# A change to a kernel

A Trainium2 kernel in Tile. Each change is traced through the code before it is run; then its result is given, and at the end why.

## The inputs

From the reference program:

~~~python
D_MODEL = 2048
BATCH = 1
SEQ = 256
DEPTH = 2
HEAD_DIM = 128
ROPE_THETA = 10000.0
Q_BLK = 128
NSA_HEADS = 8
NSA_KV_HEADS = 2
NSA_GROUP = NSA_HEADS // NSA_KV_HEADS
CMP_LEN = 32
CMP_STRIDE = 16
SEL_LEN = 64
SEL_TOPK = 16
WIN = 512
SEL_FORCE = 1.0e4
SB_HEADS = 8
DIFF_HEADS = 8
LAMBDA_STD = 0.1
N_EVEN = (DEPTH + 1) // 2
N_ODD = DEPTH // 2
DEEPNORM_ALPHA = (2.0 * DEPTH) ** 0.25
DEEPNORM_BETA = (8.0 * DEPTH) ** -0.25
LN_EPS = 1e-5
RMS_EPS = 1e-5
A_Q = NSA_HEADS * HEAD_DIM
A_KV = NSA_KV_HEADS * HEAD_DIM
A_GATES = 3 * NSA_HEADS
B_W = SB_HEADS * HEAD_DIM
EVEN_SIZES = (A_Q, A_KV, A_KV, A_KV, A_KV, A_KV, A_KV, A_GATES, A_Q, B_W, B_W, B_W, B_W)
EVEN_IN = A_Q + 6 * A_KV + A_GATES + A_Q + 4 * B_W
EVEN_OUT = A_Q + B_W
C_W = DIFF_HEADS * 2 * HEAD_DIM
ODD_SIZES = (C_W, C_W, C_W, C_W)
ODD_IN = 4 * C_W
ODD_OUT = C_W
kernel_name = 'hybrid_nsa_stickbreak_diffattn_deepnorm'
_drawn_inputs = setup_inputs
def setup_inputs(seed: int = 0) -> dict:
    key = jax.random.key(seed)
    k = jax.random.split(key, 24)
    nrm = lambda kk, shape, sc: jax.random.normal(kk, shape, jnp.float32) * sc
    d = HEAD_DIM
    return {
        'x': nrm(k[0], (BATCH, SEQ, D_MODEL), 1.0),
        'ev_w_in': nrm(k[1], (N_EVEN, D_MODEL, EVEN_IN), D_MODEL ** -0.5),
        'ev_pe_k': nrm(k[2], (N_EVEN, CMP_LEN, d), 0.1),
        'ev_pe_v': nrm(k[3], (N_EVEN, CMP_LEN, d), 0.1),
        'ev_w1_k': nrm(k[4], (N_EVEN, CMP_LEN * d, d), (CMP_LEN * d) ** -0.5),
        'ev_w2_k': nrm(k[5], (N_EVEN, d, d), d ** -0.5),
        'ev_w1_v': nrm(k[6], (N_EVEN, CMP_LEN * d, d), (CMP_LEN * d) ** -0.5),
        'ev_w2_v': nrm(k[7], (N_EVEN, d, d), d ** -0.5),
        'ev_w_out': nrm(k[8], (N_EVEN, EVEN_OUT, D_MODEL), EVEN_OUT ** -0.5 * DEEPNORM_BETA),
        'ev_ln_g': 1.0 + nrm(k[9], (N_EVEN, D_MODEL), 0.02),
        'ev_ln_b': nrm(k[10], (N_EVEN, D_MODEL), 0.02),
        'od_w_in': nrm(k[11], (N_ODD, D_MODEL, ODD_IN), D_MODEL ** -0.5),
        'od_lq1': nrm(k[12], (N_ODD, d), LAMBDA_STD),
        'od_lk1': nrm(k[13], (N_ODD, d), LAMBDA_STD),
        'od_lq2': nrm(k[14], (N_ODD, d), LAMBDA_STD),
        'od_lk2': nrm(k[15], (N_ODD, d), LAMBDA_STD),
        'od_gn_g': 1.0 + nrm(k[16], (N_ODD, DIFF_HEADS * 2 * d), 0.02),
        'od_w_out': nrm(k[17], (N_ODD, ODD_OUT, D_MODEL), ODD_OUT ** -0.5 * DEEPNORM_BETA),
        'od_ln_g': 1.0 + nrm(k[18], (N_ODD, D_MODEL), 0.02),
        'od_ln_b': nrm(k[19], (N_ODD, D_MODEL), 0.02),
    }
def setup_inputs(seed=0):
    import zlib
    import numpy as np
    out = dict(_drawn_inputs(seed))
    spreads = {}
    factors = {'ev_pe_k': 8.0,
     'ev_pe_v': 8.0,
     'ev_w1_k': 7.295,
     'ev_w2_k': 7.713,
     'ev_ln_g': 2.714,
     'od_lq1': 3.571,
     'od_lk1': 3.935,
     'od_lq2': 5.347,
     'od_lk2': 5.36,
     'od_gn_g': 8.0,
     'od_ln_g': 2.843,
     'od_ln_b': 2.913}
    for name, (base, spread) in spreads.items():
        noise = np.random.default_rng([zlib.crc32(name.encode()), seed]).standard_normal(out[name].shape)
        drawn = base * np.exp(spread * noise) if base else spread * noise
        out[name] = __import__('jax').numpy.asarray(drawn.astype(out[name].dtype))
    for name, factor in factors.items():
        out[name] = (out[name] * factor).astype(out[name].dtype)
    return out
~~~

## The kernel

This version passes the check below.

~~~python
import math
from contextlib import ExitStack
import numpy as np
import concourse.bass as bass
import concourse.tile as tile
from concourse import mybir
from concourse._compat import with_exitstack
F32 = mybir.dt.float32
F32R = mybir.dt.float32r
AF = mybir.ActivationFunctionType
ALU = mybir.AluOpType
P = 128
SEQ = 256
DM = 2048
NK = DM // P
HD = 128
NT = SEQ // P
SCALE = HD ** -0.5
BIG = 1.0e30
ALPHA = 4.0 ** 0.25
LN_EPS = 1e-5
RMS_EPS = 1e-5
LAMBDA_INIT = 0.8 - 0.6 * math.exp(-0.3)
NCMP = 15
STACK = 64 + NCMP
N_WARM = 9
LIMIT = 2
_SIZES = (1024, 256, 256, 256, 256, 256, 256, 24, 1024, 1024, 1024, 1024, 1024)
_NAMES = ("qa", "kc", "vc", "ks", "vs", "kw", "vw", "ga", "gate_a", "qb", "kb", "vb", "gate_b")
_OFF = dict(zip(_NAMES, np.cumsum((0,) + _SIZES[:-1]).tolist()))
EV_WS = (["kc", "vc", "ks", "kw"], "qa", "qb", "kb", "gate_a", "gate_b")
EV_XS_W = 390
_CW = (("cosq", 256), ("sinq", 256), ("cosk", 256), ("sink", 256), ("mpos", 256), ("mneg", 256),
       ("mcmp", 30), ("rowv", 2), ("ident", 128))
_CO = {}
_o = 0
for _n, _w in _CW:
    _CO[_n] = (_o, _w)
    _o += _w
NCST = _o
def _constants():
    pos = np.arange(SEQ, dtype=np.float32)
    inv = np.float32(10000.0) ** (-np.arange(0, HD, 2, dtype=np.float32) / np.float32(HD))
    ang = (pos[:, None] * inv[None, :]).astype(np.float32)
    cos = np.cos(ang).T.astype(np.float32)
    sin = np.sin(ang).T.astype(np.float32)
    c = np.zeros((P, NCST), np.float32)
    def put(name, a):
        o, w = _CO[name]
        c[:, o:o + w] = a
    cc = np.concatenate([cos, cos], 0)
    ss = np.concatenate([sin, -sin], 0)
    put("cosq", cc * np.float32(-SCALE))
    put("sinq", ss * np.float32(-SCALE))
    put("cosk", cc)
    put("sink", ss)
    q = np.arange(P)[:, None]
    k = np.arange(P)[None, :]
    z = np.zeros((P, P), np.float32)
    put("mpos", np.concatenate([z, np.where(k > q, BIG, 0.0)], 1))
    put("mneg", np.concatenate([z, np.where(k >= q, -BIG, 0.0)], 1))
    t = np.arange(SEQ).reshape(NT, P).T[:, :, None]
    n = np.arange(NCMP)[None, None, :]
    put("mcmp", np.where(16 * n + 31 > t, BIG, 0.0).reshape(P, 30))
    put("rowv", np.where(t[:, :, 0] >= 31, 1.0, 0.0))
    put("ident", np.eye(P))
    return c
@with_exitstack
def hybrid_trunk(ctx: ExitStack, tc: tile.TileContext, a):
    nc = tc.nc
    PS = bass.MemoryType.PSUM
    cpool = ctx.enter_context(tc.tile_pool(name="cpool", bufs=1))
    wpool = ctx.enter_context(tc.tile_pool(name="wpool", bufs=1))
    upool = ctx.enter_context(tc.tile_pool(name="upool", bufs=1))
    work = ctx.enter_context(tc.tile_pool(name="work", bufs=1))
    small = ctx.enter_context(tc.tile_pool(name="small", bufs=4))
    pp = ctx.enter_context(tc.tile_pool(name="pp", bufs=1, space=PS))
    NU = 28
    NW = 12
    def unit(name, shape, dt=F32):
        return upool.tile([P] + list(shape), dt, tag="unit", bufs=NU, name=name)
    def wk(name, shape, parts=P, dt=F32):
        return work.tile([parts] + list(shape), dt, tag="w", bufs=NW, name=name)
    def acc(name):
        return pp.tile([P, 512], F32, tag="acc", bufs=4, name=name)
    def ps_s(name):
        return pp.tile([P, 512], F32, tag="m", bufs=4, name=name)
    def ps_t(name):
        return pp.tile([P, 512], F32, tag="m", bufs=4, name=name)
    def ps_o(name):
        return pp.tile([P, 512], F32, tag="m", bufs=4, name=name)
    zero = cpool.tile([P, 512], mybir.dt.bfloat16, name="zero")
    nc.vector.memset(zero, 0.0)
    idle = ps_o("idle")
    for _ in range(N_WARM):
        nc.tensor.matmul(idle, zero[:, :P], zero, start=True, stop=True)
    def split(h, l, src):
        nc.scalar.copy(h, src)
        nc.vector.tensor_sub(l, src, h.bitcast(F32))
    def mm3(o, lhs, rhs, start, stop):
        (ah, al), (bh, bl) = lhs, rhs
        nc.tensor.matmul(o, ah, bh, start=start, stop=False, skip_group_check=True)
        nc.tensor.matmul(o, ah, bl, start=False, stop=False, skip_group_check=True)
        nc.tensor.matmul(o, al, bh, start=False, stop=stop, skip_group_check=True)
    def raw_tile(n):
        return wpool.tile([P, 2048], F32, tag="wr", bufs=3, name="wr")[:, :n]
    def part(name, n):
        return wpool.tile([P, 1024], F32R, tag=name, bufs=4, name=name)[:, :n]
    def unit_part(name, n):
        return unit(name, [1024], F32R)[:, :n]
    def load_split(src, n, alloc=part, pieces=None, m=1):
        raw = raw_tile(n)
        if not pieces:
            nc.sync.dma_start(raw, src)
        out = []
        for s in range(2):
            h, l = alloc("wh", n // 2), alloc("wl", n // 2)
            w = n // 2 // m
            for j in range(m):
                d = slice((m * s + j) * w, (m * s + j + 1) * w)
                if pieces:
                    pieces(m * s + j)
                    nc.sync.dma_start(raw[:, d], src[:, d])
                split(h[:, j * w:(j + 1) * w], l[:, j * w:(j + 1) * w], raw[:, d])
            out.append((h, l))
        return out
    staged = []
    def tick():
        for g in staged[:LIMIT]:
            if next(g, g) is g:
                staged.remove(g)
    def drain():
        while staged:
            tick()
    def ws_block(src, ps, xx, low_first):
        parts = load_split(src.rearrange("p k c -> p (k c)"), 2048)
        h, l = ([z.rearrange("p (k c) -> p k c", c=P) for z in zs] for zs in zip(*parts))
        runs = [(h, ps, slice(0, 2 * SEQ)), (l, ps[:, :SEQ], slice(0, SEQ))]
        if low_first:
            runs.reverse()
        for r, (w, o, cs) in enumerate(runs):
            for k in range(NK):
                nc.tensor.matmul(o, w[k // 8][:, k % 8], xx(k)[:, cs], start=(r + k == 0), stop=(r == 1 and k == NK - 1),
                                 skip_group_check=True)
    def ws_pair(src, i, name, xx):
        out = wk("wsum", [2, SEQ])
        for c in range(2):
            ps = acc(f"{name}{c}")
            ws_block(src[i + c], ps, xx, c == 1)
            nc.scalar.copy(out[:, c], ps[:, SEQ:])
            nc.vector.tensor_add(out[:, c], out[:, c], ps[:, :SEQ])
            tick()
        return out
    def xs_parts(src, w, kc, alloc=part, pieces=None, m=1):
        return load_split(src[:, 4 * kc:4 * kc + 4, :].rearrange("p k c -> p (k c)"), 4 * w, alloc, pieces, m)
    def xs_mm(o, t, parts, half, k0, w, xh, xl, start, stop, c0=0):
        h, l = (p.rearrange("p (k c) -> p k c", c=w) for p in parts[half])
        s = slice(t * P, (t + 1) * P)
        cs = slice(c0, c0 + o.shape[1])
        for j in range(2):
            k = k0 + 2 * half + j
            nc.tensor.matmul(o, xh(k)[:, s], h[:, j, cs], start=(start and j == 0), stop=False)
            nc.tensor.matmul(o, xh(k)[:, s], l[:, j, cs], start=False, stop=False)
            nc.tensor.matmul(o, xl(k)[:, s], h[:, j, cs], start=False, stop=(stop and j == 1))
    def xs_group(src, w, name, xh, xl):
        ps = [acc(f"{name}{t}") for t in range(NT)]
        for kc in range(4):
            parts = xs_parts(src, w, kc)
            for t, half in [(t, half) for t in range(NT) for half in range(2)]:
                xs_mm(ps[t][:, :w], t, parts, half, 4 * kc, w, xh, xl, kc + half == 0, kc + half == 4)
            tick()
        return ps
    def xs_apart(src, name, xh, xl, in_units, orders, ready, n_last=1, m=1):
        parts = [None] * 4
        for t in range(NT):
            n = n_last if t == NT - 1 else 1
            for c in range(n):
                w = 512 // n
                ps = acc(f"{name}{t}{c}")
                for i, kc in enumerate(orders[t]):
                    if parts[kc] is None:
                        parts[kc] = xs_parts(src, 512, kc, unit_part if kc in in_units else part, m=m)
                    for half in range(2):
                        xs_mm(ps[:, :w], t, parts[kc], half, 4 * kc, 512, xh, xl, i + half == 0, i + half == 4, c * w)
                    tick()
                ready(t, c * w, ps[:, :w])
    cst = cpool.tile([P, NCST], F32, name="cst")
    sml = cpool.tile([P, 112], F32, name="sml")
    def C(name):
        o, w = _CO[name]
        return cst[:, o:o + w]
    def new_lhs(name):
        return [unit(f"{name}{i}", [2, 2, SEQ], F32R) for i in range(8)]
    def lhs_of(parts):
        return [lambda k, j=j: parts[k // 2][:, k % 2, j, :] for j in range(2)]
    def both_of(parts):
        return lambda k: parts[k // 2][:, k % 2].rearrange("p j t -> p (j t)")
    def two(parts, j, i):
        return parts[i][:, :, j, :]
    xT = new_lhs("xT")
    xh, xl = lhs_of(xT)
    xx = both_of(xT)
    xraw = [unit("xraw", [4, SEQ]) for _ in range(4)]
    def load_x(i, k, n):
        nc.sync.dma_start(xraw[i][:, k:k + n], a["xT"][:, 4 * i + k:4 * i + k + n, :])
    def split_x(i, k, n):
        xr = xraw[i][:, k:k + n]
        m = min(n, 2)
        for j in range(0, n, m):
            u, b = divmod(4 * i + k + j, 2)
            split(two(xT, 0, u)[:, b:b + m], two(xT, 1, u)[:, b:b + m], xr[:, j:j + m])
    def first_groups(srcs, w):
        ps = [[acc(f"ev0_{t}") for t in range(NT)], [ps_o(f"ev1_{t}") for t in range(NT)]]
        for kc in range(4):
            n = 1 if kc == 0 else 2
            raws = [raw_tile(4 * w) for _ in srcs]
            for k0 in range(0, 4, n):
                load_x(kc, k0, n)
                if k0 % 2 == 0:
                    hl = [(part("wh", 2 * w), part("wl", 2 * w)) for _ in srcs]
                for g, src in enumerate(srcs):
                    begin = kc + k0 + g == 0
                    (nc.scalar if begin else nc.sync).dma_start(
                        raws[g][:, k0 * w:(k0 + n) * w],
                        src[:, 4 * kc + k0:4 * kc + k0 + n, :].rearrange("p k c -> p (k c)"))
                    if begin:
                        nc.scalar.preload_act_table_set("natural_log_exp_and_others")
                split_x(kc, k0, n)
                for g in range(len(srcs)):
                    h, l = (z[:, (k0 % 2) * w:(k0 % 2 + n) * w] for z in hl[g])
                    split(h, l, raws[g][:, k0 * w:(k0 + n) * w])
                    for t in range(NT):
                        s = slice(t * P, (t + 1) * P)
                        for j in range(n):
                            k = 4 * kc + k0 + j
                            o, cs = ps[g][t][:, :w], slice(j * w, (j + 1) * w)
                            nc.tensor.matmul(o, xh(k)[:, s], h[:, cs], start=(k == 0), stop=False)
                            nc.tensor.matmul(o, xh(k)[:, s], l[:, cs], start=False, stop=False)
                            nc.tensor.matmul(o, xl(k)[:, s], h[:, cs], start=False, stop=(k == NK - 1))
        return ps
    first = first_groups([a["ev_xs"][0], a["ev_xs"][1]], EV_XS_W)
    ident = C("ident")
    rst1 = cpool.tile([P, 2, 256], F32, name="rst1")
    rst0 = cpool.tile([P, 2, 128], F32, name="rst0")
    for r in (rst1, rst0):
        nc.gpsimd.memset(r, 1.0)
        nc.gpsimd.memset(r[:, :, r.shape[2] - 1:], 0.0)
    rst = (rst0, rst1)
    nlam = cpool.tile([P, 1], F32, name="nlam")
    gn1 = cpool.tile([P, NK], F32, name="gn1")
    def load_constants():
        nc.sync.dma_start(cst, a["cst"])
        nc.sync.dma_start(sml, a["sml"])
        lqk = wk("lqk", [4, HD])
        nc.sync.dma_start(lqk, bass.AP(tensor=a["lqk"].tensor, offset=a["lqk"].offset, ap=[[0, P], [HD, 4], [1, HD]]))
        lsum = cpool.tile([P, 4], F32, name="lsum")
        ljunk = wk("ljunk", [HD])
        for i in range(2):
            nc.vector.scalar_tensor_tensor(ljunk, lqk[:, 2 * i], 1.0, lqk[:, 2 * i + 1], op0=ALU.mult, op1=ALU.mult,
                                           accum_out=lsum[:, i:i + 1])
        nc.scalar.activation(lsum[:, 2:4], lsum[:, 0:2], AF.Exp)
        nc.vector.scalar_tensor_tensor(nlam, lsum[:, 3:4], LAMBDA_INIT, lsum[:, 2:3], op0=ALU.subtract, op1=ALU.subtract)
        nc.vector.tensor_scalar(gn1, sml[:, 64:80], 1.0 - LAMBDA_INIT, None, op0=ALU.mult)
    def rope(ps, cos, sin, out):
        t1 = wk("rope1", [2, SEQ])
        t2 = wk("rope2", [2, SEQ])
        bc = lambda x: x[:, None, :].to_broadcast([x.shape[0], 2, SEQ])
        nc.vector.tensor_mul(t1, ps, bc(cos))
        nc.vector.tensor_mul(t2[0:64], ps[64:128], bc(sin[64:128]))
        nc.vector.tensor_mul(t2[64:128], ps[0:64], bc(sin[0:64]))
        nc.vector.tensor_add(out, t1, t2)
    def log_sigmoid_parts(g, w, tag):
        e = wk(tag, [512])[:, :w]
        nc.scalar.activation(e, g, AF.Abs)
        nc.scalar.activation(e, e, AF.Exp, scale=-1.0)
        nc.scalar.activation(e, e, AF.Ln, bias=1.0)
        return e
    def sigmoid_from(g, w):
        e = log_sigmoid_parts(g, w, "sg_e")
        nc.vector.scalar_tensor_tensor(e, g, 0.0, e, op0=ALU.min, op1=ALU.subtract)
        nc.scalar.activation(e, e, AF.Exp)
        return e
    def silu(g, w):
        e = sigmoid_from(g, w)
        s = wk("silu", [512])[:, :w]
        nc.vector.tensor_mul(s, e, g)
        return s
    def rsqrt(out, v, n, name):
        y = small.tile([P, n], F32, name=name + "y")
        u = small.tile([P, n], F32, name=name + "u")
        nc.scalar.activation(y, v, AF.Ln)
        nc.scalar.activation(y, y, AF.Exp, scale=-0.5)
        nc.vector.tensor_mul(u, y, y)
        nc.vector.tensor_mul(u, u, v)
        nc.vector.tensor_scalar(u, u, -0.5, 1.5, op0=ALU.mult, op1=ALU.add)
        nc.vector.tensor_mul(out, u, y)
    def softmax_rows(ps, n, mask, name):
        sm = wk(name, [2, 256])
        st = small.tile([P, 6], F32, name=name + "st")
        for c in range(2):
            nc.vector.tensor_tensor_reduce(out=sm[:, c, :n], in0=ps[:, c, :], in1=mask[:, 256 - n:], op0=ALU.add,
                                           op1=ALU.min, scale=1.0, scalar=3.0e38, accum_out=st[:, c:c + 1])
        for c in range(2):
            nc.scalar.activation(sm[:, c, :n], sm[:, c, :n], AF.Exp, scale=-1.0, bias=st[:, c:c + 1],
                                 accum_out=st[:, 2 + c:3 + c])
        nc.vector.reciprocal(st[:, 4:6], st[:, 2:4])
        return sm, st[:, 4:6]
    def transposed(p, t, ps):
        for k in range(t + 1):
            o = (t + k) * P
            nc.tensor.transpose(ps[:, o:o + P], p[:, k * P:(k + 1) * P], ident)
    def add_pv(o, v, pT, start, stop):
        nc.tensor.matmul(o, v(0), pT[:, 0:256], start=start, stop=False, skip_group_check=True)
        nc.tensor.matmul(o[:, P:], v(1), pT[:, 256:384], start=False, stop=stop, skip_group_check=True)
    ws, xs = a["ev_ws"], a["ev_xs"]
    vsw = [unit(f"vsw{i}", [NT, 512], F32R) for i in range(2)]
    vb = [unit(f"vb{i}", [NT, 512]) for i in range(2)]
    gat = cpool.tile([P, NT, 24], F32, name="gat")
    for g in range(4):
        if g == 2:
            load_constants()
        ps = first[g] if g < 2 else xs_group(xs[g], EV_XS_W, f"ev{g}_", xh, xl)
        for t in range(NT):
            if g == 0:
                s = sigmoid_from(ps[t][:, :24], 24)
                nc.vector.tensor_copy(gat[:, t], s)
            c0 = 24 if g == 0 else 0
            while c0 < EV_XS_W:
                d = EV_XS_W * g + c0 - 24
                n = min(EV_XS_W - c0, 512 - d % 512)
                dst = slice(d % 512, d % 512 + n)
                if d < 512:
                    split(vsw[0][:, t, dst], vsw[1][:, t, dst], ps[t][:, c0:c0 + n])
                else:
                    nc.scalar.copy(vb[d // 512 - 1][:, t, dst], ps[t][:, c0:c0 + n])
                c0 += n
    gv = gat.rearrange("p t (h b) -> p t h b", b=3)
    gcmp = cpool.tile([P, NT, 8], F32, name="gcmp")
    nc.vector.tensor_mul(gcmp, gv[:, :, :, 0], C("rowv")[:, :, None].to_broadcast([P, NT, 8]))
    kvT = unit("kvT", [2, 2, SEQ])
    for i in range(2):
        ps = ws_pair(ws, 2 * i, f"kc{i}", xx)
        nc.scalar.copy(kvT[:, i], ps)
    kr = [unit(f"kr{i}", [2, 2, SEQ], F32R) for i in range(2)]
    for i in range(2):
        ps = ws_pair(ws, 4 + 2 * i, f"kr{i}", xx)
        k = wk("kr", [2, SEQ])
        rope(ps, C("cosk"), C("sink"), k)
        split(kr[0][:, :, i, :], kr[1][:, :, i, :], k)
    kcmpT = cpool.tile([P, 2, NCMP], F32, name="kcmpT")
    vcmp = cpool.tile([STACK, 2, HD], F32R, name="vcmp")
    pcTs = unit("pcT", [2, 2 * SEQ], F32R)
    pcT = [pcTs[:STACK, j] for j in range(2)]
    for z in (vcmp.rearrange("p h n -> p (h n)"), *pcT):
        nc.vector.tensor_copy(z, zero[:STACK, :z.shape[1]])
    made = set()
    def compress(i):
        blk = unit("blk", [32, 30])
        base = kvT[:, i, 0, 0:1]
        src = bass.AP(tensor=base.tensor, offset=base.offset,
                      ap=[list(base.ap[0]), [1, 32], [SEQ, 2], [16, NCMP]])
        pe = sml[:, 32 * i:32 * i + 32]
        nc.vector.tensor_add(blk.rearrange("p l (h n) -> p l h n", h=2), src,
                             pe[:, :, None, None].to_broadcast([P, 32, 2, NCMP]))
        w1s = []
        def load_w1(c):
            w1s.append([unit("w1", [8, HD]) for _ in range(2)])
            for j in range(2):
                nc.sync.dma_start(w1s[c][j], a["w1"][i, :, 16 * c + 8 * j:16 * c + 8 * j + 8, :])
        yield
        load_w1(0)
        yield
        load_w1(1)
        ps = ps_s("cmp1")
        for c, w1 in enumerate(w1s):
            for l2 in range(16):
                l = 16 * c + l2
                j = l % 4
                nc.tensor.matmul(ps[32 * j:32 * j + 30, :HD], blk[:, l, :], w1[l2 // 8][:, l2 % 8, :],
                                 start=(l < 4), stop=(l >= 28), skip_group_check=True)
        hs = wk("cmph", [HD])
        h4 = wk("cmph4", [4, HD], 30)
        for j in range(4):
            nc.vector.tensor_copy(h4[:, j], ps[32 * j:32 * j + 30, :HD])
        nc.vector.tensor_add(h4[:, 0:2], h4[:, 0:2], h4[:, 2:4])
        nc.vector.tensor_add(h4[:, 0], h4[:, 0], h4[:, 1])
        e = h4[:, 2]
        nc.scalar.activation(e, h4[:, 0], AF.Abs)
        nc.scalar.activation(e, e, AF.Exp, scale=-1.0)
        nc.scalar.activation(e, e, AF.Ln, bias=1.0)
        nc.vector.scalar_tensor_tensor(e, h4[:, 0], 0.0, e, op0=ALU.min, op1=ALU.subtract)
        nc.scalar.activation(e, e, AF.Exp)
        nc.vector.tensor_mul(hs[:30], h4[:, 0], e)
        for _ in range(2):
            yield
        pt = ps_t("cmpt")
        nc.tensor.transpose(pt[:, :30], hs[:30], ident[:30, :30])
        hT = wk("cmphT", [30])
        nc.vector.tensor_copy(hT, pt[:, :30])
        w2 = wk("w2", [HD])
        nc.sync.dma_start(w2, a["w2"][i])
        yield
        ps2 = ps_s("cmp2")
        if i == 0:
            nc.tensor.matmul(ps2[:, :30], w2, hT, start=True, stop=True)
            nc.vector.tensor_copy(kcmpT.rearrange("p h n -> p (h n)"), ps2[:, :30])
        else:
            for h in range(2):
                nc.tensor.matmul(ps2[:NCMP, h * HD:(h + 1) * HD], hT[:, h * NCMP:(h + 1) * NCMP], w2,
                                 start=True, stop=True)
            v = vcmp.rearrange("p h n -> p (h n)")
            split(v[0:NCMP], v[64:64 + NCMP], ps2[:NCMP, :256])
            nc.scalar.copy(v[32:32 + NCMP], ps2[:NCMP, :256])
        made.add(i)
    oT = new_lhs("oT")
    hold = {}
    def held(i):
        if i // 2 not in hold:
            hold[i // 2] = unit("hold", [4, SEQ])
        return hold[i // 2][:, 2 * (i % 2):2 * (i % 2) + 2]
    def nsa_proj(i):
        ps = ws_pair(ws, 8 + 2 * i, f"qa{i}", xx)
        qc = wk("qc", [2, SEQ])
        nc.scalar.activation(qc, ps, AF.Copy, scale=-SCALE)
        qr = wk("qr", [2, SEQ])
        rope(ps, C("cosq"), C("sinq"), qr)
        qs = unit("qs", [2, 2, SEQ], F32R)
        split(qs[:, 0], qs[:, 1], qr)
        return qc, qs
    def nsa_attn(i, qc, qs):
        while 0 not in made:
            yield
        kv = i // 2
        sc = ps_s("sc")
        scv = sc[:, :60].rearrange("p (h t n) -> p h t n", h=2, t=NT)
        for h in range(2):
            for t in range(NT):
                nc.tensor.matmul(scv[:, h, t, :], qc[:, h, t * P:(t + 1) * P], kcmpT[:, kv, :], start=True, stop=True)
        pc = small.tile([P, 4, NCMP], F32, name="pc", bufs=2)
        stc = small.tile([P, 12], F32, name="stc")
        m2 = C("mcmp")[:, None, :].to_broadcast([P, 2, 30])
        nc.vector.tensor_add(pc.rearrange("p (h t) n -> p h (t n)", h=2), sc[:, :60].rearrange("p (h x) -> p h x", h=2), m2)
        bc4 = lambda x: x[:, :, None].to_broadcast([P, 4, NCMP])
        nc.vector.tensor_reduce(stc[:, 0:4], pc, op=ALU.min, axis=mybir.AxisListType.X)
        nc.vector.tensor_sub(pc, pc, bc4(stc[:, 0:4]))
        nc.scalar.activation(pc, pc, AF.Exp, scale=-1.0)
        nc.vector.tensor_reduce(stc[:, 4:8], pc, op=ALU.add, axis=mybir.AxisListType.X)
        nc.vector.reciprocal(stc[:, 8:12], stc[:, 4:8])
        nc.vector.tensor_mul(stc[:, 8:12].rearrange("p (h t) -> p h t", h=2),
                             stc[:, 8:12].rearrange("p (h t) -> p h t", h=2),
                             gcmp[:, :, 2 * i:2 * i + 2].rearrange("p t h -> p h t"))
        nc.vector.tensor_mul(pc, pc, bc4(stc[:, 8:12]))
        def scores(h):
            hh = 2 * i + h
            out = []
            for t in range(NT):
                n = (t + 1) * P
                s = ps_s("ss")[:, :2 * n].rearrange("p (b n) -> p b n", b=2)
                mm3(s, [qs[:, j, h, t * P:(t + 1) * P] for j in range(2)], [z[:, kv, :, :n] for z in kr], True, True)
                p, r = softmax_rows(s, n, C("mpos"), "sm")
                nc.vector.tensor_mul(r, r, gv[:, t, hh, 1:3])
                for b in range(2):
                    nc.vector.tensor_scalar(p[:, b, :n], p[:, b, :n], r[:, b:b + 1], None, op0=ALU.mult)
                out.append(p)
            return out
        def turned(h, p):
            p0, p1 = ps_t("pT0").rearrange("p (b q) -> p b q", b=2), ps_t("pT1")[:, :256].rearrange("p (b q) -> p b q", b=2)
            for b in range(2):
                nc.tensor.transpose(p0[:, b, :P], p[0][:, b, :P], ident)
                nc.tensor.transpose(p0[:, b, P:], p[1][:, b, :P], ident)
                nc.tensor.transpose(p1[:, b], p[1][:, b, P:], ident)
            split(pk0[0][:, :, h], pk0[1][:, :, h], p0)
            split(pk1[0][:, :, h], pk1[1][:, :, h], p1)
        p0 = scores(0)
        yield
        yield
        tc_ = ps_t("tcmp")
        for x in range(4):
            nc.tensor.transpose(tc_[:NCMP, x * P:(x + 1) * P], pc[:, x, :], ident)
        pT = pcT[i % 2]
        split(pT[0:NCMP], pT[32:32 + NCMP], tc_[:NCMP, :])
        nc.scalar.copy(pT[64:64 + NCMP], tc_[:NCMP, :])
        pk0 = [unit(f"pk0{j}", [2, 2, SEQ], F32R) for j in range(2)]
        pk1 = [wk(f"pk1{j}", [2, 2, P], P, F32R) for j in range(2)]
        turned(0, p0)
        p1 = scores(1)
        yield
        yield
        turned(1, p1)
        yield
        while 1 not in made:
            yield
        po = ps_o("po")
        late = po.rearrange("p (h t) -> p h t", h=2)[:, :, P:]
        v = lambda k, b: [z[:, k, b * 256 + kv * HD:b * 256 + (kv + 1) * HD] for z in vsw]
        for b in range(2):
            mm3(po, v(0, b), [z[:, b].rearrange("p h q -> p (h q)") for z in pk0], b == 0, False)
            mm3(late, v(1, b), [z[:, b] for z in pk1], False, False)
        nc.tensor.matmul(po, vcmp[:, kv], pT, start=False, stop=True, skip_group_check=True)
        po = po.rearrange("p (h t) -> p h t", h=2)
        nc.scalar.copy(held(i), po)
    def sb_proj(i):
        ps = ws_pair(ws, 16 + 2 * i, f"qb{i}", xx)
        qb = wk("qc", [2, SEQ])
        nc.scalar.activation(qb, ps, AF.Copy, scale=SCALE)
        ps = ws_pair(ws, 24 + 2 * i, f"kb{i}", xx)
        kb = wk("qr", [2, SEQ])
        nc.scalar.copy(kb, ps)
        ks = unit("ks", [2, 2, SEQ], F32R)
        split(ks[:, 0], ks[:, 1], kb)
        q1 = wk("q1", [2, 2, P], P, F32R)
        split(q1[:, 0], q1[:, 1], qb[:, :, P:])
        return qb, kb, q1, ks
    def sb_attn(i, qb, kb, q1, ks):
        a = []
        for t in range(NT):
            n = (t + 1) * P
            zp = ps_s("sz")[:, :2 * n]
            for h in range(2):
                o = zp[:, h * n:(h + 1) * n]
                if t == 0:
                    nc.tensor.matmul(o, qb[:, h, :P], kb[:, h, :P], start=True, stop=True)
                else:
                    mm3(o, [q1[:, j, h] for j in range(2)], [ks[:, j, h] for j in range(2)], True, True)
            z = wk("sbz", [512])[:, :2 * n]
            z3 = z.rearrange("p (h n) -> p h n", h=2)
            nc.vector.tensor_add(z3, zp.rearrange("p (h n) -> p h n", h=2),
                                 C("mneg")[:, None, 256 - n:].to_broadcast([P, 2, n]))
            e = log_sigmoid_parts(z, 2 * n, "sbe")
            nc.vector.scalar_tensor_tensor(e, z, 0.0, e, op0=ALU.max, op1=ALU.add)
            cum = wk("sbc", [512])[:, :2 * n]
            nc.vector.tensor_tensor_scan(cum[:, ::-1], rst[t].rearrange("p h n -> p (h n)")[:, ::-1], e[:, ::-1], 0.0,
                                         op0=ALU.mult, op1=ALU.add)
            nc.vector.tensor_sub(z, z, cum)
            nc.scalar.activation(z, z, AF.Exp)
            a.append(z3)
        yield
        yield
        aT = []
        for h in range(2):
            pT = ps_t(f"pTb{h}")
            for t in range(NT):
                transposed(a[t][:, h], t, pT)
            pTs = wk(f"pTs{h}", [384])
            nc.scalar.copy(pTs, pT[:, :384])
            aT.append(pTs)
        yield
        po = ps_o("po").rearrange("p (h t) -> p h t", h=2)
        for h in range(2):
            hh = 2 * i + h
            v = lambda k: vb[hh // 4][:, k, hh % 4 * HD:(hh % 4 + 1) * HD]
            add_pv(po[:, h, :], v, aT[h], True, True)
        nc.scalar.copy(held(4 + i), po)
    def gate_pair(i):
        ps = ws_pair(ws, 32 + 2 * i, f"gate{i}", xx)
        s = silu(ps.rearrange("p c t -> p (c t)"), 512)
        nc.vector.tensor_mul(s, s, held(i).rearrange("p c t -> p (c t)"))
        split(two(oT, 0, i), two(oT, 1, i), s.rearrange("p (c t) -> p c t", c=2))
    steps = [(nsa_proj, nsa_attn, i) for i in range(4)] + [(sb_proj, sb_attn, i) for i in range(4)]
    for n, (proj, attn, i) in enumerate(steps):
        now = proj(i)
        if n < 2:
            staged.append(compress(n))
        if n == 0:
            first = now
        elif n == 1:
            staged.append(attn(0, *first))
            staged.append(attn(1, *now))
        else:
            staged.append(attn(i, *now))
    for i in range(8):
        gate_pair(i)
    def cols(halves, c):
        return halves[c // 2][:, c % 2 * 512:(c % 2 + 1) * 512]
    def load_gb(g_src, b_src):
        gb = []
        for src in (g_src, b_src):
            us = [unit("lngb", [1024]) for _ in range(2)]
            for j in range(2):
                nc.sync.dma_start(us[j], src[j * 1024:(j + 1) * 1024].partition_broadcast(P))
            gb.append(us)
        return gb
    def out_layer(wout, lhs, resid, name, finish, g=None, n_last=1):
        oh, ol = lhs_of(lhs)
        stats = [small.tile([P, 8, 6], F32, name=f"bn{t}", bufs=2) for t in range(NT)]
        count = [0] * NT
        def ready(c, t, c0, ps):
            n = ps.shape[1]
            r = cols(resid[t], c)[:, c0:c0 + n]
            nc.vector.scalar_tensor_tensor(r, r, ALPHA, ps, op0=ALU.mult, op1=ALU.add)
            nc.vector.bn_stats(stats[t][:, count[t]], r)
            count[t] += 1
            end = c == 3 and c0 + n == 512
            if end:
                mv = small.tile([P, 8], F32, name="mv")
                nc.vector.bn_aggr(mv[:, 0:2], stats[t][:, :count[t]])
                mean, var, y, ve, u, rstd, nmr = (mv[:, j:j + 1] for j in range(7))
                nc.scalar.activation(y, var, AF.Ln, bias=eps)
                nc.vector.tensor_scalar(ve, var, LN_EPS, None, op0=ALU.add)
                nc.scalar.activation(y, y, AF.Exp, scale=-0.5)
                nc.vector.scalar_tensor_tensor(u, y, ve, y, op0=ALU.mult, op1=ALU.mult)
                nc.vector.scalar_tensor_tensor(nmr, mean, -1.0, y, op0=ALU.mult, op1=ALU.mult)
                nc.vector.tensor_scalar(u, u, -0.5, 1.5, op0=ALU.mult, op1=ALU.add)
                nc.vector.tensor_mul(nmr, nmr, u)
                nc.vector.tensor_mul(rstd, u, y)
            if g is not None:
                nc.vector.tensor_mul(r, r, cols(g, c)[:, c0:c0 + n])
            if end:
                f = finish(t, rstd, nmr)
                next(f)
                staged.append(f)
        for c in range(3):
            ps = xs_group(wout[c], 512, f"{name}{c}_", oh, ol)
            for t in range(NT):
                ready(c, t, 0, ps[t])
        xs_apart(wout[3], f"{name}3_", oh, ol, (0, 1), ((0, 1, 2, 3), (2, 3, 0, 1)),
                 lambda t, c0, ps: ready(3, t, c0, ps), n_last)
    eps = cpool.tile([P, 1], F32, name="eps")
    nc.vector.memset(eps, LN_EPS)
    resid = []
    for t in range(NT):
        x = [unit(f"x{t}", [1024]) for _ in range(2)]
        for j in range(2):
            nc.sync.dma_start(x[j], a["x"][t * P:(t + 1) * P, j * 1024:(j + 1) * 1024])
        resid.append(x)
    yT = new_lhs("yT")
    def normalise(t, scale, bias):
        for c in range(4):
            r = cols(resid[t], c)
            nc.scalar.activation(r, r, AF.Identity, scale=scale, bias=bias)
        yield
        ts = slice(t * P, (t + 1) * P)
        for c in range(4):
            pt = ps_t("yt")
            y = wk("yt", [4, P])
            for k in range(4):
                nc.tensor.transpose(pt[:, k * P:(k + 1) * P], cols(resid[t], c)[:, k * P:(k + 1) * P], ident)
            for k in range(4):
                j = 4 * c + k
                nc.vector.tensor_scalar(y[:, k], pt[:, k * P:(k + 1) * P], sml[:, 80 + j:81 + j], sml[:, 96 + j:97 + j],
                                        op0=ALU.mult, op1=ALU.add)
            for j in range(2):
                split(two(yT, 0, 2 * c + j)[:, :, ts], two(yT, 1, 2 * c + j)[:, :, ts], y[:, 2 * j:2 * j + 2])
            yield
    out_layer(a["ev_wo"], oT, resid, "eo", normalise)
    yh, yl = lhs_of(yT)
    yy = both_of(yT)
    ws, xs = a["od_ws"], a["od_xs"]
    v1 = [[unit(f"v1_{g}", [NT, 512], F32R) for _ in range(2)] for g in range(4)]
    xs_apart(xs[0], "odv0_", yh, yl, (2, 3), ((0, 1, 2, 3),) * 2, lambda t, c0, ps: split(*[z[:, t] for z in v1[0]], ps), m=2)
    def scale_resid(g, b):
        for c in range(4):
            for t in range(NT):
                r = cols(resid[t], c)
                nc.vector.tensor_mul(r, r, cols(g, c))
                nc.vector.tensor_add(r, r, cols(b, c))
                yield
    staged.append(scale_resid(*load_gb(a["ev_g"], a["ev_b"])))
    for g in range(1, 4):
        ps = xs_group(xs[g], 512, f"odv{g}_", yh, yl)
        for t in range(NT):
            split(*[z[:, t] for z in v1[g]], ps[t])
    o1 = []
    rms = cpool.tile([P, 8, NT], F32, name="rms")
    def diff_proj(h):
        ps = ws_pair(ws, 4 * h, f"q{h}", yy)
        q = wk("qr", [2, SEQ])
        rope(ps, C("cosq"), C("sinq"), q)
        ps = ws_pair(ws, 4 * h + 2, f"k{h}", yy)
        k = wk("qc", [2, SEQ])
        rope(ps, C("cosk"), C("sink"), k)
        ks = unit("ks", [2, 2, SEQ], F32R)
        split(ks[:, 0], ks[:, 1], k)
        q1 = wk("q1", [2, 2, P], P, F32R)
        split(q1[:, 0], q1[:, 1], q[:, :, P:])
        return q, k, q1, ks
    def diff_attn(h, q, k, q1, ks):
        yield
        ps_ = []
        for t in range(NT):
            n = (t + 1) * P
            s = ps_s("sd")[:, :2 * n].rearrange("p (b n) -> p b n", b=2)
            for c in range(2):
                if t == 0:
                    nc.tensor.matmul(s[:, c], q[:, c, :P], k[:, c, :P], start=True, stop=True)
                else:
                    mm3(s[:, c], [q1[:, j, c] for j in range(2)], [ks[:, j, c] for j in range(2)], True, True)
            p, r = softmax_rows(s, n, C("mpos"), "sm")
            nc.vector.tensor_mul(r[:, 1:2], r[:, 1:2], nlam)
            nc.scalar.activation(p[:, 1, :n], p[:, 1, :n], AF.Copy, scale=r[:, 1:2])
            nc.vector.scalar_tensor_tensor(p[:, 0, :n], p[:, 0, :n], r[:, 0:1], p[:, 1, :n], op0=ALU.mult, op1=ALU.add)
            ps_.append(p[:, 0])
        yield
        yield
        aT = ps_t("aT")
        for t in range(NT):
            transposed(ps_[t], t, aT)
        aTs = [wk(f"aTs{j}", [384], P, F32R) for j in range(2)]
        split(*aTs, aT[:, :384])
        yield
        po = ps_o("po").rearrange("p (t e) -> p t e", t=NT)
        vv = lambda kt: [z[:, kt, (h % 2) * 256:(h % 2) * 256 + 256] for z in v1[h // 2]]
        aa = lambda j: [z[:, j * P:(j + 1) * P] for z in aTs]
        mm3(po[:, 0], aa(0), vv(0), True, True)
        mm3(po[:, 1], aa(1), vv(0), True, False)
        mm3(po[:, 1], aa(2), vv(1), False, True)
        if h % 2 == 0:
            o1.append(unit("o1", [NT, 512]))
        o = o1[-1][:, :, (h % 2) * 256:(h % 2) * 256 + 256]
        nc.vector.tensor_copy(o, po)
        ss = small.tile([P, NT], F32, name="ss")
        for t in range(NT):
            sq = wk("sq", [256])
            nc.scalar.activation(sq, po[:, t], AF.Square, accum_out=ss[:, t:t + 1])
        nc.vector.tensor_scalar(ss, ss, 1.0 / 256.0, RMS_EPS, op0=ALU.mult, op1=ALU.add)
        rsqrt(rms[:, h], ss, NT, "rms")
    for h in range(8):
        staged.append(diff_attn(h, *diff_proj(h)))
    oT = new_lhs("oT1")
    def gate_group(g):
        ps = xs_group(xs[4 + g], 512, f"odg{g}_", yh, yl)
        sg = []
        for t in range(NT):
            s = silu(ps[t], 512)
            for j in range(2):
                sl = slice(j * 256, j * 256 + 256)
                nc.vector.scalar_tensor_tensor(s[:, sl], o1[g][:, t, sl], rms[:, 2 * g + j, t:t + 1], s[:, sl],
                                               op0=ALU.mult, op1=ALU.mult)
            sg.append(s)
        return sg
    def gate_out(g, sg):
        yield
        for j in range(2):
            pt = ps_t("ot").rearrange("p (b t) -> p b t", b=2)
            for b in range(2):
                for t in range(NT):
                    c = 2 * j + b
                    nc.tensor.transpose(pt[:, b, t * P:(t + 1) * P], sg[t][:, c * P:(c + 1) * P], ident)
            for b in range(2):
                c = 2 * j + b
                gs = gn1[:, 4 * g + c:4 * g + c + 1]
                h, l = (two(oT, z, 2 * g + j)[:, b] for z in range(2))
                nc.scalar.activation(h, pt[:, b], AF.Copy, scale=gs)
                nc.vector.scalar_tensor_tensor(l, pt[:, b], gs, h.bitcast(F32),
                                               op0=ALU.mult, op1=ALU.subtract)
    for g in range(4):
        staged.append(gate_out(g, gate_group(g)))
    drain()
    g, b = load_gb(a["od_g"], a["od_b"])
    def store(t, scale, bias):
        last = t == NT - 1
        us = [None] * 4
        if last:
            us = [None, ps_s("u1"), ps_s("u2"), ps_t("u3")]
            diag = wk("diag", [P])
            for c in range(1, 4):
                nc.tensor.matmul(us[c], ident, cols(b, c), start=True, stop=False)
            nc.vector.tensor_scalar(diag, ident, bias, None, op0=ALU.mult)
            for c in range(1, 4):
                nc.tensor.matmul(us[c], diag, cols(g, c), start=False, stop=True)
        yield
        for c in range(4):
            r = cols(resid[t], c)
            u = us[c]
            if u is None:
                u = wk("u", [512])
                nc.vector.scalar_tensor_tensor(u, cols(g, c), bias, cols(b, c), op0=ALU.mult, op1=ALU.add)
            n = 256 if last and c in (0, 3) else 512
            for j in range(0, 512, n):
                nc.vector.scalar_tensor_tensor(r[:, j:j + n], r[:, j:j + n], scale, u[:, j:j + n],
                                               op0=ALU.mult, op1=ALU.add)
                nc.sync.dma_start(a["out"][t * P:(t + 1) * P, c * 512 + j:c * 512 + j + n], r[:, j:j + n])
            yield
    out_layer(a["od_wo"], oT, resid, "oo", store, g, 2)
    drain()
def _layout(x, ev_w_in, ev_pe_k, ev_pe_v, ev_w1_k, ev_w2_k, ev_w1_v, ev_w2_v, ev_w_out, ev_ln_g, ev_ln_b,
            od_w_in, od_lq1, od_lk1, od_lq2, od_lk2, od_gn_g, od_w_out, od_ln_g, od_ln_b):
    f = lambda z: np.ascontiguousarray(np.asarray(z))
    def grouped(w, width):
        n = w.shape[1] // width
        return f(w.reshape(NK, P, n, width).transpose(2, 1, 0, 3))
    x = np.asarray(x)[0]
    w = np.asarray(ev_w_in)[0]
    col = lambda n: w[:, _OFF[n]:_OFF[n] + _SIZES[_NAMES.index(n)]]
    ws_cols = [col(n) for n in ("kc", "vc", "ks", "kw", "qa", "qb", "kb", "gate_a", "gate_b")]
    xs_cols = [col(n) for n in ("ga", "vs", "vw", "vb")]
    wo = np.asarray(od_w_in)[0]
    q, k, v, g = (wo[:, i * DM:(i + 1) * DM] for i in range(4))
    qk = np.concatenate([q.reshape(DM, 8, 256), k.reshape(DM, 8, 256)], axis=2).reshape(DM, 2 * DM)
    return {
        "x": f(x),
        "xT": f(x.T.reshape(NK, P, SEQ).transpose(1, 0, 2)),
        "cst": _constants(),
        "sml": f(np.concatenate([np.asarray(ev_pe_k)[0].T, np.asarray(ev_pe_v)[0].T,
                                 np.asarray(od_gn_g)[0].reshape(NK, P).T,
                                 np.asarray(ev_ln_g)[0].reshape(NK, P).T,
                                 np.asarray(ev_ln_b)[0].reshape(NK, P).T], axis=1)),
        "lqk": f(np.concatenate([np.asarray(z) for z in (od_lq1, od_lk1, od_lq2, od_lk2)], axis=0)),
        "ev_ws": grouped(np.concatenate(ws_cols, axis=1), P),
        "ev_xs": grouped(np.concatenate(xs_cols, axis=1), EV_XS_W),
        "w1": f(np.stack([np.asarray(z)[0].reshape(32, P, HD).transpose(1, 0, 2) for z in (ev_w1_k, ev_w1_v)])),
        "w2": f(np.stack([np.asarray(z)[0] for z in (ev_w2_k, ev_w2_v)])),
        "ev_wo": grouped(np.asarray(ev_w_out)[0], 512),
        "ev_g": f(np.asarray(ev_ln_g)[0]),
        "ev_b": f(np.asarray(ev_ln_b)[0]),
        "od_ws": grouped(qk, P),
        "od_xs": grouped(np.concatenate([v, g], axis=1), 512),
        "od_wo": grouped(np.asarray(od_w_out)[0], 512),
        "od_g": f(np.asarray(od_ln_g)[0]),
        "od_b": f(np.asarray(od_ln_b)[0]),
    }
def build(arrays):
    import concourse.bacc as bacc
    nc = bacc.Bacc("TRN2", target_bir_lowering=False, num_devices=1)
    aps = {n: nc.dram_tensor(f"in_{n}_dram", v.shape, mybir.dt.from_np(v.dtype), kind="ExternalInput").ap()
           for n, v in arrays.items()}
    aps["out"] = nc.dram_tensor("out_0_dram", (SEQ, DM), F32, kind="ExternalOutput").ap()
    with tile.TileContext(nc) as tc:
        hybrid_trunk(tc, aps)
    return nc
def kernel(**inputs):
    from concourse.bass_utils import run_bass_kernel_spmd as run
    arrays = _layout(**inputs)
    nc = build(arrays)
    r = run(nc, [{f"in_{n}_dram": v for n, v in arrays.items()}], core_ids=[0])
    return r.results[0]["out_0_dram"].reshape(1, SEQ, DM)
~~~

## The check

Each version is built for the chip and then run in the instruction-level simulator with its race detector on. The run must end, and the outputs must be finite and agree with the reference within bounds. A version can fail by a data race, a semaphore race, a deadlock, NaN or inf, wrong values, a read of memory that it has not written, or a refusal by the build. The simulator fills memory that was never written with NaN and refuses most reads of bytes that still belong to an earlier tile. Tile gives a tile its slot at its first write; tiles of one tag take their slots in the order in which the code first writes them, while other ready work may be reordered; a deadlock over slots is found when the kernel is built.

## Change 1, to the kernel above

~~~diff
--- before.py
+++ after.py
@@ -75,7 +75,7 @@
     work = ctx.enter_context(tc.tile_pool(name="work", bufs=1))
     small = ctx.enter_context(tc.tile_pool(name="small", bufs=4))
     pp = ctx.enter_context(tc.tile_pool(name="pp", bufs=1, space=PS))
-    NU = 28
+    NU = 25
     NW = 12
     def unit(name, shape, dt=F32):
         return upool.tile([P] + list(shape), dt, tag="unit", bufs=NU, name=name)
~~~

### Trace

1. The diff has one hunk: `NU = 28` becomes `NU = 25`. It sets `bufs=NU` for tag "unit" in `upool`, 4 KiB per partition per slot at most. No shape, index, PSUM tile, other tag or instruction moves, and SBUF use shrinks by 12 KiB.

2. The question is whether, at the first write of a unit, 25 earlier units are still waiting for accesses written later. That could be a deadlock. Units are counted in code order, each from first write to last access.

3. Opening: `xT` 8 and one `xraw` at a time give 9. `xraw` then ends. `vsw` 2, `vb` 2, `kvT` 1, `kr` 2 and `pcTs` 1 bring the standing set to 16.

4. Compression. After `nsa_proj(1)`, `qs0`, `qs1`, `blk` and the first `w1` pair are live. The first tick inside `nsa_proj(2)` runs `load_w1(1)`: 16 + 2 + 1 + 4 = 23, and the matmuls after it end five of those. `compress(1)` then writes its `blk` and ends `kvT`, leaving 15 standing. Its `load_w1(1)` comes in `nsa_proj(3)`: 15 + 3 `qs` + 5 = 23.

5. NSA attention, with `staged[:LIMIT]` holding two generators. In `sb_proj(0)`, head pair 0 writes two `pk0` and ends `qs0` in `scores(1)`; `ks0` follows. In `sb_proj(1)`, pair 1 writes its `pk0`: 15 + `qs1..3` + 2 + 1 + 2 = 23. `scores(1)` ends `qs1`, then pair 0's `pk0` end and `held(0)` adds a hold: 21. In `sb_proj(2)`, pairs 2 and 3 overlap: 15 + `qs3` + 2 + `hold` + `ks0`, `ks1` + 2 = 23. `qs3` ends before the second hold, so 23 is repeated. `ks2` comes after pair 2's `pk0` end, at 22.

6. Stick-breaking and gates. After pair 3, `kr`, `vsw`, `pk0` and `pcTs` are gone. At the end of `sb_proj(3)`: `xT` 8, `vb` 2, holds 3, `ks` 2 = 15. `gate_pair(i)` adds one `oT` unit each while holds end in pairs; at i = 6 the set is 8 + 7 + 1 = 16.

7. First output layer. `resid` adds 4 to `oT` 8 and `xT` ends. `xs_apart(..., (0, 1), ((0,1,2,3),(2,3,0,1)))` takes four `unit_part` tiles for each of kc 0 and 1: 8 + 4 + 8 = 20. These stay live into t = 1. Could `normalise(0)` push this past 25? `next(f)` runs only its activations. The kc 2 matmuls end `oT4` and `oT5`, and the tick after kc 2 writes `yT0`, `yT1`: 20. The kc 3 matmuls end `oT6` and `oT7`, and the tick after kc 3 writes `yT2`, `yT3`: 20. The kc 0 matmuls then end four parts and two `oT` units before `yT4`, `yT5`: 16, and kc 1 ends four parts and two `oT` units more: the last pair makes 12. The peak is 20, five slots spare.

8. Odd values. `resid` 4 + `yT` 8 + eight parts from `in_units` (2, 3) = 20. `ready` for t = 0 writes `v1[0]`: 22. The parts end with t = 1. `load_gb` then gives 12 + 2 + 4 = 18, `v1[1]` makes 18 again, since `scale_resid` has ended two gain tiles by then, and `scale_resid` has run all eight pieces before `v1[2]`. Even with all four gain tiles kept, `v1[2]` would make 22 and `v1[3]` 24.

9. Differential attention. Standing 12 + `v1` 8 = 20. `ks0` makes 21; its last read is the second tick of `diff_proj(1)`, before `ks1`. In `diff_proj(2)`, attention 0 writes `o1`: 20 + `ks1` + 1 = 22, then `ks1` ends and `ks2` restores 22. Attention 1 ends two `v1` units, so each later pair trades two `v1` for one `o1`. The total falls from there.

10. Odd gates. `gate_out(g)` writes two units of the new `oT`, while `gate_group(g)` ends `o1[g]`. At the start of g = 3: 12 + 1 + 4 = 17. `drain()` completes the last two `oT` units, and `yT` has had its last read.

11. Last output layer. `oT` 8 + `resid` 4 + gain and bias 4 = 16, plus eight `unit_part` tiles = 24. `n_last=2` splits t = 1 into two columns sharing `parts`, so all eight stay live longer. `store` takes its scratch from `wk` and PSUM, not from "unit". The count remains 24.

12. Could a reused slot be overwritten early? The release depends on all accessors, and Tile issues the semaphores; three fewer slots only bring reuse waits forward. Those waits point to accesses earlier in code order, so they close no cycle with the unchanged tags.

13. Forecast: the build completes. The riskiest writes are the final weight parts in step 11, at 24 live of 25. They close on `store` using no unit. Arithmetic is unchanged.

Verdict before the run: it passes the check (chance of passing: 93 in 100).

### Result

The version passed the check.

## Why change 1 passed

A near version deadlocked:

~~~text
DeadlockException: Deadlock detected!
Tile sm_2466 (needed by I-2468, InstCustomDveAnt from kernel.py::301) is waiting for a slot of tag 'w' of pool 'work' (bufs=10); all of that tag's slots are held by pk10_2434, pk11_2435, q1_2033, q1_2375, qc_1840, qc_2207, qr_2028, qr_2370, sm_2452, wsum_2378.
Tile kb30_2898 (needed by I-2909, InstMatmult from kernel.py::143) is waiting for a slot of tag 'acc' of pool 'pp' (bufs=4); all of that tag's slots are held by kb20_2567, kb21_2676, qb30_2746, qb31_2835.
[cut]
~~~

From that version to this one:

~~~diff
--- before.py
+++ after.py
@@ -76,6 +76,6 @@
     small = ctx.enter_context(tc.tile_pool(name="small", bufs=4))
     pp = ctx.enter_context(tc.tile_pool(name="pp", bufs=1, space=PS))
-    NU = 28
-    NW = 10
+    NU = 25
+    NW = 12
     def unit(name, shape, dt=F32):
         return upool.tile([P] + list(shape), dt, tag="unit", bufs=NU, name=name)
~~~

The tightest place for tag "unit" holds 24 live tiles against `NU = 25`. In the first output layer, `oT` 8, `resid` 4 and eight `unit_part` tiles make 20; at t = 1 each kc then ends two `oT` units before its tick writes two `yT` units. In the last layer, 16 standing tiles plus eight parts make 24, and `store` takes no unit.

The near run shows what `NW = 12` prevents. With ten "w" slots, the message lists two `pk1`, two each of `q1`, `qc` and `qr`, one `wsum` and `sm_2452`. `sm_2466` is the eleventh. The `pk1` tiles and `sm_2452` wait on `turned(1, p1)`, which needs `sm_2466`; `sb_attn` needs later "w" tiles. The `acc` wait follows from that.

With twelve, `sm_2466` fits. Pair 3's two `sm` tiles would make 13 in strict code order, so likely pair 2's `turned(1, p1)` transposes run ahead: two `ss`, `pT0` and `pT1` fit the four "m" slots. That schedule is not printed. The deciding rule, first writes in order within a tag while other ready work may move, is the stated check's, and the message shows it.

On a chip. No chip run of this version is shown, and a pass in the simulator leaves that open.

The trace in hindsight. The forecast was right. Step 11 decided it: it recounts to 24 of 25. The 23s of step 4, the first two 23s of step 5, the 22s of steps 8 and 9 and the 17 of step 10 also recount. The end of step 5 is false: pair 3's `scores(1)` is the last reader of `kr` and runs before the second hold, and pair 2's `pk0` end before it too, so that hold makes 19, not 23, and `ks2` comes at 20, not 22. The error is an overcount, so the peak of 24 stands. Step 12 leaps at "they close no cycle with the unchanged tags": "w" was never counted, and strict code order there reaches at least 13 of 12, so its freedom from deadlock rests on reordering. The pass settles that doubt for this build, and the "unit" count too.

To carry over. When a slot count of a shared tag is cut in staged generator code, count live tiles tick by tick at each first write, and where the count exceeds the slots check whether the releasing reads can run ahead.
